# A change to a kernel

A Trainium2 kernel in raw Bass. Each change is traced through the code before it is run; then its result is given, and at the end why.

## The inputs

From the reference program:

~~~python
D_MODEL = 1024
BATCH = 1
SEQ = 2048
DEPTH = 1
CHUNK = 64
EPS = 1e-6
NEG = -1e30
A_HEADS = 8
A_KV_HEADS = 2
A_HEAD_DIM = 64
A_WINDOW = 128
A_WIN_CHUNKS = A_WINDOW // CHUNK
B_HEADS = 8
B_HEAD_DIM = 64
B_KV_RANK = 128
IDX_HEADS = 8
IDX_DIM = 64
TOPK_MAX = 256
Q_BLOCK = 128
REL_BUCKETS = 32
REL_MAX_DIST = 128
N_BIAS_HEADS = A_HEADS + B_HEADS
D_FF = ((-(-8 * D_MODEL // 3)) + 255) // 256 * 256
A_Q_W = A_HEADS * A_HEAD_DIM
A_KV_W = A_KV_HEADS * A_HEAD_DIM
B_Q_W = B_HEADS * B_HEAD_DIM
IDX_Q_W = IDX_HEADS * IDX_DIM
SPLITS = [A_Q_W, A_KV_W, A_KV_W, B_Q_W, B_KV_RANK, IDX_Q_W, IDX_DIM, IDX_HEADS, D_MODEL, D_MODEL]
D_IN = sum(SPLITS)
kernel_name = "hybrid_swa_sink_dsa_gated_trunk"
_drawn_inputs = setup_inputs
def setup_inputs(seed: int = 0) -> dict:
    key = jax.random.key(seed)
    ks = jax.random.split(key, 20)
    f32 = jnp.float32
    def nrm(k, shape, scale):
        return jax.random.normal(k, shape, f32) * scale
    def gain(k, shape):
        return 1.0 + 0.02 * jax.random.normal(k, shape, f32)
    return {
        "x": jax.random.normal(ks[0], (BATCH, SEQ, D_MODEL), f32),
        "norm1_g": gain(ks[1], (DEPTH, D_MODEL)),
        "w_in": nrm(ks[2], (DEPTH, D_MODEL, D_IN), D_MODEL ** -0.5),
        "rel_bias": nrm(ks[3], (REL_BUCKETS, N_BIAS_HEADS), 0.5),
        "sinks": nrm(ks[4], (DEPTH, A_HEADS), 0.5),
        "kv_norm_g": gain(ks[5], (DEPTH, B_KV_RANK)),
        "w_uk": nrm(ks[6], (DEPTH, B_KV_RANK, B_HEAD_DIM), B_KV_RANK ** -0.5),
        "w_uv": nrm(ks[7], (DEPTH, B_KV_RANK, B_HEAD_DIM), B_KV_RANK ** -0.5),
        "w_branch_a": nrm(ks[8], (DEPTH, A_Q_W, D_MODEL), A_Q_W ** -0.5),
        "w_branch_b": nrm(ks[9], (DEPTH, B_Q_W, D_MODEL), B_Q_W ** -0.5),
        "w_out": nrm(ks[10], (DEPTH, D_MODEL, D_MODEL), D_MODEL ** -0.5),
        "norm2_g": gain(ks[11], (DEPTH, D_MODEL)),
        "w_ffn_gate": nrm(ks[12], (DEPTH, D_MODEL, D_FF), D_MODEL ** -0.5),
        "w_ffn_up": nrm(ks[13], (DEPTH, D_MODEL, D_FF), D_MODEL ** -0.5),
        "w_ffn_down": nrm(ks[14], (DEPTH, D_FF, D_MODEL), D_FF ** -0.5),
        "norm_f_g": gain(ks[15], (D_MODEL,)),
    }
def setup_inputs(seed=0):
    import zlib
    import numpy as np
    out = dict(_drawn_inputs(seed))
    spreads = {}
    factors = {'norm1_g': 5.125, 'sinks': 8.0, 'kv_norm_g': 8.0, 'norm2_g': 3.851, 'norm_f_g': 2.862}
    for name, (base, spread) in spreads.items():
        noise = np.random.default_rng([zlib.crc32(name.encode()), seed]).standard_normal(out[name].shape)
        drawn = base * np.exp(spread * noise) if base else spread * noise
        out[name] = __import__('jax').numpy.asarray(drawn.astype(out[name].dtype))
    for name, factor in factors.items():
        out[name] = (out[name] * factor).astype(out[name].dtype)
    return out
~~~

## The kernel

This version passes the check below. Parts that the changes do not touch are left out, as marked.

~~~python
import numpy as np
import concourse.bass as bass
from concourse import mybir
from contextlib import ExitStack
P = 128
ROWS = 512
JT = ROWS // P
HEADS, HD = 8, 64
KVH = 2
NEG = -1e30
EPS = 1e-6
LOWEST = -3e38
# ... lines 13 to 20 left out
    def made(self, sem, key, by=1):
        self.now[sem.name] = self.now.get(sem.name, 0) + by
        self.seen[(sem.name, key)] = self.now[sem.name]
        return by
    def n(self, sem, key):
        return self.known.get((sem.name, key), 1)
def trunk_program(nc, io, known):
# ... lines 28 to 30 left out
    SEQ, D = x.shape[1], x.shape[2]
    DFF = io["w_ffn_gate"].shape[2]
    NB = SEQ // ROWS
    KT = D // P
# ... lines 35 to 40 left out
    n, made = C.n, C.made
    w_in = io["w_in"][0]
    COL = dict(aq=0, ak=512, av=640, bq=768, lat=1280, iq=1408, ikw=1920, gate=1992)
    with ExitStack() as ctx:
        top = (nc.sbuf_base + 63) // 64 * 64
        place = [top]
# ... lines 47 to 75 left out
        SS, SQA, SQB, SQC = (new(s, [P, JT], f32) for s in ("SS", "SQA", "SQB", "SQC"))
        CNT, NEED = (new(s, [P, JT], f32) for s in ("CNT", "NEED"))
# ... lines 78 to 139 left out
        XH = at("XH", [P, JT, D], f32, r1)
        X1 = at("X1", [P, JT, D], f32, r1 + 16384)
# ... lines 142 to 155 left out
        def sem(name):
            return ctx.enter_context(nc.semaphore(name))
# ... lines 158 to 168 left out
        var_ready, std_ready, rinv_ready = sem("var_ready"), sem("std_ready"), sem("rinv_ready")
# ... lines 170 to 185 left out
        gate_first = [[sem(f"gate_first{i}{s}") for s in "ab"] for i in range(2)]
        masked, negmax, probs, values_done = sem("masked"), sem("negmax"), sem("probs"), sem("values_done")
        x_copied, sink_ready, sums_whole = sem("x_copied"), sem("sink_ready"), sem("sums_whole")
        inverted, fold_set = sem("inverted"), sem("fold_set")
        pt_hi, pt_ready = sem("pt_hi"), sem("pt_ready")
        o_step, o_ready, ot_ready = sem("o_step"), sem("o_ready"), sem("ot_ready")
        sum_out, o_added, o_scaled, o_folded, o_last = (sem(s) for s in ("sum_out", "o_added", "o_scaled", "o_folded", "o_last"))
        sum_in, x_shifted = [sem(f"sum_in{i}") for i in range(2)], [sem(f"x_shifted{i}") for i in range(2)]
        oh_ready, os_ready = sem("oh_ready"), [sem(f"os_ready{s}") for s in range(2)]
        gated, merged, m_hi, m_split = sem("gated"), sem("merged"), sem("m_hi"), sem("m_split")
# ... lines 196 to 202 stand in the diff
        near_turned, near_hi, near_ready, near_valued = (sem(s) for s in ("near_turned", "near_hi", "near_ready", "near_valued"))
        near_copied, near_summed, near_inverted = sem("near_copied"), sem("near_summed"), sem("near_inverted")
        near_normed, near_kept = sem("near_normed"), sem("near_kept")
# ... lines 206 to 209 left out
        def bank(key):
            return PLACES[C.known.get(("place", key), 0)]
        def in_tiles(t):
            return t[:, :].rearrange("p (e q) -> p e q", e=4)
        def rows_bank(stage, b, half, j):
            return bank((*stage, b, half, j))
        def rows_job(stage, b, half, q, j):
            return (*stage, b, half, q) if j == JT - 1 else (*stage, b, half, q, j)
        def scores_bank(u, c):
            return bank(("lg", u)) if u[0:2] == (0, "b") else logits((u, c))
        def logits(key):
            return LP[C.known.get(("place", key), 0) // 2 % 2]
        def trans(key):
            return in_tiles(bank(key))
        def weights(w, rows, c0, width=P):
            return w[rows[0] * P:(rows[-1] + 1) * P, c0:c0 + width].rearrange("(k p) c -> p k c", p=P)
        def proj_jobs(b, kind, tiles, width=P):
            return [((kind, b, m), weights(w_in, range(KT), COL[kind] + m * P, width)) for m in range(tiles)]
# ... lines 228 to 269 left out
        PAIRS = JT * HEADS // 2
# ... lines 271 to 284 left out
        def first_at(b, kind, p):
            return all_groups(b).index((kind, p, 0))
        def end_at(b, kind, p):
            return all_groups(b).index(last_group(b, kind, p)[1:])
        def quad_end(b, kind, q):
            return end_at(b, kind, 2 * q + 1)
# ... lines 291 to 299 left out
        def mask_times(b):
            times = [first_at(b, "a", p) - 6 for p in range(PAIRS)] if b == 0 else []
            for p in range(PAIRS):
                steps = 2 * len(chunks_of(pair_heads(b, "b", p)[0][1]))
                for m in range(steps):
                    early = (steps - 1 - m) * len(groups(b, "b", p)) // steps
                    times.append(first_at(b, "b", p) - 4 - (early if p else (steps - 1 - m) * 2 // steps))
            return rising(times)
        def score_times(b):
            times = [first_at(b, "a", p) - 9 for p in range(PAIRS)] if b == 0 else []
            masks, ring, k = mask_times(b)[len(times):], 2 if b else 4, 0
            for p in range(PAIRS):
                for _, u, _ in pair_heads(b, "b", p):
                    for c, w in chunks_of(u):
                        count = len(halves(c, w))
                        for a in range(count):
                            late, soon = masks[k] - (3 if p else 2) - (count - 1 - a), masks[k] - 1
# ... lines 317 to 319 left out
        def exp_times(b):
            times = [first_at(b, "a", p) - 4 for p in range(PAIRS)] if b == 0 else []
            for p in range(PAIRS):
                i, count = first_at(b, "b", p), len(groups(b, "b", p))
                times += [i - (4 if count > 3 else 3), i - 2]
                if len(chunks_of(pair_heads(b, "b", p)[0][1])) > 1:
                    times += [i, i + (2 if count > 6 else 1)]
            return rising(times)
        def due(times, i):
            return sum(t == i for t in times)
        LASTQ = PAIRS // 2 - 1
        def sums_at(b, kind, q):
# ... lines 332 to 344 stand in the diff
            return 13 if NEAR_FIRST[q] % 4 == 1 else 12
        def pair_place(b, key):
            if b + 1 == NB or key[0] not in ("fg", "fu"):
# ... lines 348 to 350 left out
        def near_values_load(b, key):
            k, place = pair_place(b, key)
            for q in NEAR[k] if k is not None else ():
                if place == max(NEAR_FIRST[q], 0) // 2 + 3:
                    return q
            return None
        def near_load(b, key):
            if b + 1 == NB:
                return None
            if key == ("wo", b, 0, 0):
# ... lines 361 to 364 left out
            k, place = pair_place(b, key)
            for q in NEAR[k][1:] if k is not None else ():
                if place == NEAR_FIRST[q - 1] // 2 + 4:
# ... lines 368 to 403 left out
        def _(sp):
# ... lines 405 to 408 left out
            def load_constants():
# ... lines 410 to 413 left out
                for i, (dst, src) in enumerate(consts):
                    made(const_in, i, 16)
                    sp.dma_start(dst, src, allow_slow_non_contiguous=True).then_inc(const_in, 16)
# ... lines 417 to 429 left out
            def spill(key):
                kind, b, m = key
                rows = slice(b * ROWS, (b + 1) * ROWS)
                if kind == "iq" and m == 0 and b + 1 < NB:
                    sp.wait_ge(bank_full, n(bank_full, ("xt", b, KT - 1)))
# ... lines 435 to 485 left out
            def load_scores(b, j):
                w = width_of(b, j)
                made(sc_in, (b, j), 16)
                sp.dma_start(SCD[:, j, 0:w], io["scd"][b, j, :, 0:w]).then_inc(sc_in, 16)
# ... lines 490 to 493 left out
            def load_near(b, q):
# ... lines 495 to 497 left out
                elif b > 1:
                    sp.wait_ge(near_scored, n(near_scored, (b - 1, len(NEAR_FIRST) - 1)))
                made(near_in, (b, q), 64)
                keys = slice(b * ROWS + (j - 1) * P, b * ROWS + (j + 1) * P)
# ... lines 502 to 516 left out
                sp.wait_ge(ak_out, n(ak_out, (NB - 1, 1)))
                sp.wait_ge(ftab_out, 256)
                load_table(0, TABA, tab_in, 0)
                load_table(1, TABB, tabb_in, 0)
            def hand_sums(b, q):
                j, g = q // 2, q % 2
                sp.wait_ge(inverted, n(inverted, (b, "b", q)))
                made(sum_out, (b, q), 16)
                sp.dma_start(io["rsd"][b, j, 4 * g:4 * g + 4, :].rearrange("h r -> r h"), RS[:, j, 4 * g:4 * g + 4],
                             allow_slow_non_contiguous=True).then_inc(sum_out, 16)
            def load_sums(b, q):
                j, g = q // 2, q % 2
                sp.wait_ge(sum_out, n(sum_out, (b, q)))
                if q >= 2:
                    sp.wait_ge(o_scaled, n(o_scaled, (b, q - 2)))
                made(sum_in[q % 2], (b, q), 32)
                for s in range(2):
                    sp.dma_start(RR[q % 2][s * HD:(s + 1) * HD, :, :],
                                 io["rsd"][b, j, 4 * g:4 * g + 4, :].rearrange("(e s) r -> s e r", s=2)[s].partition_broadcast(HD)
                                 ).then_inc(sum_in[q % 2], 16)
            def shift_halves(b, q):
                sp.wait_ge(x_copied, n(x_copied, (b, "b", q)))
                if q >= 2:
                    sp.wait_ge(o_scaled, n(o_scaled, (b, q - 2)))
                made(x_shifted[q % 2], (b, q), 64)
                j, g = q // 2, q % 2
                for s in range(2):
                    own, other = (XV[q % 2][i * HD:(i + 1) * HD, :, :].rearrange("d (e s) r -> d e s r", s=2)[:, :, s, :]
                                  for i in (s, 1 - s))
                    r = slice(s * HD, (s + 1) * HD)
                    sp.dma_start(XZ[q % 2][r, :, :], other).then_inc(x_shifted[q % 2], 16)
                    sp.dma_start(OTB[r, 2 * g:2 * g + 2, j * P:(j + 1) * P], own).then_inc(x_shifted[q % 2], 16)
# ... lines 549 to 578 left out
            for i, (key, src) in enumerate(JOBS):
# ... lines 580 to 591 left out
                sp.dma_start(raw, src).then_inc(w_in_sem[i % 2], 16)
                if i == 1:
                    load_constants()
                b = key[2] if key[0] == "fd" else key[1]
                LAST = PARTS[-1][0]
# ... lines 597 to 604 stand in the diff
                        for s in range(2):
# ... lines 606 to 620 stand in the diff
                    q = near_values_load(b, key)
                    if q is not None:
                        if q == 0:
                            sp.wait_ge(bank_full, n(bank_full, ("x2t", b, 1, KT // 2 - 1)))
# ... lines 625 to 641 left out
                if key == ("fd", LAST, NB - 1, 1, len(PARTS[-1]) // 2 - 1):
                    for j in range(JT):
                        sp.wait_ge(y_ready, n(y_ready, (NB - 1, j)))
                        sp.dma_start(out[0, (NB - 1) * ROWS + j * P:(NB - 1) * ROWS + (j + 1) * P, :], X1[:, j, :]
# ... lines 646 to 649 left out
        def _(pool):
            def attend(b, first_job):
# ... lines 652 to 675 left out
                def lower_near(i):
                    u = units(b, "a")[i]
                    nc.gpsimd.tensor_scalar(NM[:, i % 4, :], MX[:, i % 4, :], -1.0, None, ALU.mult).then_inc(negmax, made(negmax, u))
# ... lines 679 to 691 left out
                def fold(q):
# ... lines 693 to 695 left out
                    nc.gpsimd.tensor_tensor(XZ[s][:, :, :], XZ[s][:, :, :], o, ALU.add).then_inc(o_added, made(o_added, (b, q)))
                    pool.wait_ge(o_added, n(o_added, (b, q)))
                    pool.wait_ge(sum_in[s], n(sum_in[s], (b, q)))
                    nc.gpsimd.tensor_tensor(o, XZ[s][:, :, :], RR[s][:, :, :], ALU.mult).then_inc(o_scaled, made(o_scaled, (b, q)))
# ... lines 700 to 720 left out
                for i in range(FIRST, len(all_groups(b)) + AFTER):
                    for kind, q in quads(b):
                        if i == (sums_at(b, kind, q) - 1 if b else quad_end(b, kind, q)):
                            whole_sums(kind, q)
                    for u in range(PAIRS // 2):
                        if b == 0 and i == first_at(b, "a", 2 * u + 1) - 6:
# ... lines 727 to 732 left out
                    while lowered[0] < len(lower_times) and lower_times[lowered[0]] <= i:
                        lower(lowered[0])
                        lowered[0] += 1
                        if lowered[0] == len(lower_times):
# ... lines 737 to 743 stand in the diff
            def split(i):
                src = JOBS[i][1]
                k, width = (src.shape[1], src.shape[2]) if src.shape[2] <= P else (SLOTS, P)
# ... lines 747 to 751 left out
                nc.gpsimd.tensor_scalar(hi, raw, 1.0, 1.0, ALU.mult, ALU.mult).then_inc(w_hi, 1)
                pool.wait_ge(w_hi, i + 1)
                nc.gpsimd.tensor_tensor(lo, raw, hi.bitcast(f32), ALU.subtract).then_inc(w_split, 1)
            def near_norm(b, q):
                j, hs = q // 2, slice(4 * (q % 2), 4 * (q % 2) + 4)
                pool.wait_ge(near_inverted, n(near_inverted, (b, q)))
# ... lines 758 to 767 stand in the diff
                if key[0] == "fu" and key[2] == 0:
                    scale_late(key[1])
                if key[0] != "br" or key[2] > 1:
# ... lines 771 to 781 stand in the diff
            job_no = [0]
            def take(kind, sem_, key, use):
                places = rings[kind][taken[kind] % len(rings[kind])]
# ... lines 785 to 790 left out
                C.seen[("place", use)] = places[0]
# ... lines 792 to 796 left out
            def job(mhi, mlo, release, ready=None, todo=None, owed=0, beside=None, ring="bank"):
# ... lines 798 to 813 left out
            def branch(b, m, s, beside=None):
# ... lines 815 to 817 left out
                for c in range(2):
# ... lines 819 to 829 left out
                    last.then_inc(bank_full, made(bank_full, ("br", b, m + c, s)))
            def rows(stage, b, shi, slo, part, ready, beside=iter(()), between=None):
                for half in range(D // ROWS):
                    dst = [take("bank" if half else "low", rows_added, (b, stage, half, j), (*stage, b, half, j)) for j in range(JT)]
                    count = len(part) // 2 - (2 if half and between else 0)
                    for q in range(count):
# ... lines 836 to 839 left out
                        for j in range(JT):
                            r = slice(j * P, (j + 1) * P)
                            for kk in range(2):
                                s = 2 * q + kk
                                if half == 0 and j == 0:
# ... lines 845 to 847 left out
                            if j == JT - 1 or q == len(part) // 2 - 1:
                                last.then_inc(bank_full, made(bank_full, rows_job(stage, b, half, q, j)))
                            if half and (q, j) >= (len(part) // 2 - 2, 2):
                                next(beside, None)
# ... lines 852 to 859 stand in the diff
                            hi, lo = (t[w][:, :, :].rearrange("p (k s) c -> p k (s c)", k=2) for t in (WHI, WLO))
                            for kk in range(2):
                                s = 2 * q + kk
                                last = three(dst[j][:, :], shi[:, s, r], slo[:, s, r], hi[:, kk, :], lo[:, kk, :],
# ... lines 864 to 870 stand in the diff
                for k in range(squares.shape[1]):
                    yield
                    pe.wait_ge(ready, n(ready, (*key[1:], k)))
# ... lines 874 to 878 left out
            for s in range(2):
                dst = take("bank", ftab_ready, s, ("ft", s))
# ... lines 881 to 956 left out
            def attend(b):
# ... lines 958 to 989 left out
                    dst = in_tiles(take("trans", pt_ready, (b, kind, p, g), (b, kind, p, g)))
# ... lines 991 to 999 left out
                def values(kind, p, g):
# ... lines 1001 to 1025 left out
                    dst = in_tiles(take("trans", ot_ready, (b, kind, j), ("on", b, kind, j)))
# ... lines 1027 to 1057 left out
            def near(b, part_no, h):
                for q in NEAR[part_no] if b < NB else ():
# ... lines 1060 to 1069 left out
                    for p, turn_after, value_after in ((2 * q, turn, value), (2 * q + 1, turn_next, near_last(q))):
# ... lines 1071 to 1078 left out
                        if since == value_after:
                            if p % 2 == 0:
                                near.bank = take("near_values", near_kept, (b, q), ("near v", b, q))
                                pe.wait_ge(near_v[q % 2], n(near_v[q % 2], (b, q)))
                            dst = near.bank[:, p % 2 * 2 * P:(p % 2 + 1) * 2 * P]
# ... lines 1084 to 1094 left out
            for b in range(NB):
                for _ in ahead[0] if b else attend(b):
                    pass
                for m in range(0, KT, 2):
                    for s in range(2):
                        if m or s:
                            branch(b, m, s)
                def turn(t):
# ... lines 1103 to 1111 stand in the diff
                            if j % 2 and k % 2:
                                last.then_inc(bank_full, made(bank_full, ("x2t", b, t, k // 2)))
                def first_gate():
# ... lines 1115 to 1117 left out
                    dst = take("pair", silu_ready, (b, 0), key)
                    pe.wait_ge(w_split, i + 1)
                    for t, s in [(0, s) for s in range(KT)] + [(1, s) for s in range(KT)]:
                        if (t, s) == (0, KT - 2):
# ... lines 1122 to 1126 left out
                        r = slice(2 * t * P, 2 * (t + 1) * P)
# ... lines 1128 to 1130 left out
                        last = nc.tensor.matmul(dst[:, r], WLO[i % 2][:, s, :], hi, start=False, stop=(s == KT - 1),
                                                skip_group_check=True)
                    last.then_inc(bank_full, made(bank_full, key))
                rows(("wo",), b, MGhi, MGlo, range(KT), m_split, between=lambda: turn(0))
# ... lines 1135 to 1154 left out
        def _(act):
# ... lines 1156 to 1177 left out
            for dst, src in consts:
                act.dma_start(dst, src, allow_slow_non_contiguous=True).then_inc(const_first, 16)
# ... lines 1180 to 1188 left out
            def root_rows(b):
                act.wait_ge(var_ready, n(var_ready, (b, 0)))
                nc.scalar.activation(SS[:, :], SS[:, :], ACT.Sqrt).then_inc(std_ready, made(std_ready, (b, 0)))
            for i, j in enumerate((0, 2)):
# ... lines 1193 to 1195 left out
                nc.scalar.activation(XSQ[:, :], XN[:, j, :], ACT.Square, accum_out=SS[:, j:j + 1]).then_inc(act_squared, 1)
# ... lines 1197 to 1200 left out
            act.wait_ge(rinv_ready, n(rinv_ready, "first"))
            for j in (1, 3):
                nc.scalar.activation(XN[:, j, :], XN[:, j, :], ACT.Copy, scale=SS[:, j:j + 1]).then_inc(act_scaled, 1)
# ... lines 1204 to 1215 left out
            def attend(b):
# ... lines 1217 to 1246 left out
                def x_copy(kind, q):
                    act.wait_ge(values_done, n(values_done, last_group(b, kind, 2 * q + 1)))
                    if b and q >= 2:
                        act.wait_ge(o_added, n(o_added, (b, q - 2)))
# ... lines 1251 to 1266 left out
                for i in range(FIRST, len(seq) + AFTER):
                    if i == 0:
                        yield
                    if 0 <= i < len(seq):
# ... lines 1271 to 1275 left out
                        nc.scalar.copy(PThi[r][:, 0:w, :], trans(key)[:, 0:w, :]).then_inc(pt_hi, made(pt_hi, key))
# ... lines 1277 to 1289 left out
            def load_gate(b, m, s):
                act.wait_ge(gated, n(gated, (b, m - 2, s)))
                act.dma_start(GL[:, m % 2, s, :], io["gates"][b, s * KT + m]).then_inc(gate_in[m % 2][s], 16)
# ... lines 1293 to 1297 left out
            def near(b, part_no, h):
                for q in NEAR[part_no] if b < NB else ():
# ... lines 1300 to 1308 left out
                    for p, after in ((2 * q, near_after(q)[1]), (2 * q + 1, near_after(q)[3])):
                        if since == after:
# ... lines 1311 to 1313 left out
                            nc.scalar.copy(NPhi[p % 2][:, :, :], in_tiles(bank(("near t", b, p)))).then_inc(near_hi, made(near_hi, (b, p)))
# ... lines 1315 to 1331 left out
            def counts(b):
# ... lines 1333 to 1342 left out
                def signs(j):
# ... lines 1344 to 1346 left out
                    nc.scalar.activation(mask_of(b)[:, j, 0:w], found_at(b, j)[:, 0:w], ACT.Sign, bias=THR[:, j:j + 1].bitcast(f32),
                                         scale=-1.0, accum_out=CNT[:, j:j + 1]).then_inc(tile_signed, made(tile_signed, (b, j)))
# ... lines 1349 to 1362 left out
            def project(b):
# ... lines 1364 to 1366 left out
                for k in range(KT):
                    act.wait_ge(bank_full, n(bank_full, ("xt", b, k)))
                    bk = bank(("xt", b, k))
                    nc.scalar.activation(HThi[:, k, :], bk[:, :], ACT.Copy, scale=G1[:, k:k + 1]).then_inc(h_hi, made(h_hi, (b, 0, k)))
# ... lines 1371 to 1443 left out
            for b in range(NB):
                if b == 0:
                    for r in range(2):
                        act.wait_ge(gate_out[r], 16 * NB * KT)
# ... lines 1448 to 1456 left out
                for e in range(ET):
                    if b and e == 0:
                        act.wait_ge(o_scaled, n(o_scaled, (b, LASTQ - 1)))
                    if b and e == 2:
                        act.wait_ge(o_last, n(o_last, b))
# ... lines 1462 to 1464 left out
                for m in range(KT):
# ... lines 1466 to 1471 left out
                    nc.scalar.copy(MGhi[:, m, :], bank(("br", b, m, 1))[:, :]).then_inc(m_hi, made(m_hi, (b, m)))
# ... lines 1473 to 1475 left out
                act.wait_ge(bank_full, n(bank_full, ("br", b, KT - 1, 1)))
                for j in range(JT):
# ... lines 1478 to 1480 left out
                    act.dma_start(X1[:, j, :], x[0, b * ROWS + j * P:b * ROWS + (j + 1) * P, :]).then_inc(xr_in[j], 16)
                def square(stage, half, j):
                    act.wait_ge(rows_added, n(rows_added, (b, stage, half, j)))
                    if last_square[0] is not None:
                        act.wait_ge(rows_squared, n(rows_squared, last_square[0]))
                    last_square[0] = (b, stage, half, j)
                    nc.scalar.activation(SQJ[:, :], X1[:, j, half * ROWS:(half + 1) * ROWS], ACT.Square,
                                         accum_out=(SQB if half else SQA)[:, j:j + 1]
                                         ).then_inc(rows_squared, made(rows_squared, last_square[0]))
                def root_row(stage, which, j):
                    act.wait_ge(rows_squared, n(rows_squared, (b, stage, 1, j)))
                    nc.scalar.activation(SS[:, j:j + 1], SQB[:, j:j + 1], ACT.Sqrt, bias=SQC[:, j:j + 1], scale=1.0 / D
# ... lines 1493 to 1498 left out
                def scale_row(j):
                    act.wait_ge(rinv_ready, n(rinv_ready, (b, 1, j)))
                    nc.scalar.activation(XH[:, j, ROWS:2 * ROWS], X1[:, j, ROWS:2 * ROWS], ACT.Copy, scale=SS[:, j:j + 1]
                                         ).then_inc(rows_normed[1], made(rows_normed[1], (b, j)))
                last_square = [None]
                look("wo")
                for j in range(JT):
                    square(("wo",), 0, j)
# ... lines 1507 to 1518 stand in the diff
                        bk = bank(("x2t", b, t, p))
                        for i, k in enumerate((2 * p, 2 * p + 1)):
                            last = nc.scalar.activation(H2hi[:, k, r], bk[:, 2 * i * P:2 * (i + 1) * P], ACT.Copy, scale=G2[:, k:k + 1])
                        last.then_inc(h_hi, made(h_hi, (b, 1, t, p)))
                for part_no, part in enumerate(PARTS):
                    for i in part:
# ... lines 1525 to 1532 left out
                        nc.scalar.copy(FFhi[:, i - part[0], :], bank(("fu", b, i))[:, :]).then_inc(ff_hi, made(ff_hi, (b, i)))
# ... lines 1534 to 1539 left out
                    if part is PARTS[-1]:
                        for half in range(D // ROWS):
                            if half and b + 1 == NB:
                                load_root(2)
                            elif half:
# ... lines 1545 to 1556 left out
        def _(dve):
# ... lines 1558 to 1561 left out
            def reciprocal_std(which, key, width):
# ... lines 1563 to 1567 left out
                nc.vector.reciprocal(RV[:, :], RV[:, :]).then_inc(rinv_ready, made(rinv_ready, which))
                dve.wait_ge(rinv_ready, n(rinv_ready, which))
            def scaled_rows(b):
# ... lines 1571 to 1575 left out
                nc.vector.reciprocal(SS[:, :], SS[:, :]).then_inc(rinv_ready, made(rinv_ready, (b, 0)))
                dve.wait_ge(rinv_ready, n(rinv_ready, (b, 0)))
# ... lines 1578 to 1581 left out
            def q_heads(b, kind, m):
                bk = full((kind, b, m))
                dst = Q[:, 2 * m:2 * m + 2, :] if kind == "iq" else QS[QUERIES.index((kind, b, m)) % 2]
                for s in range(2):
# ... lines 1586 to 1588 left out
                    nc.vector.scalar_tensor_tensor(dst[o, s, :], bk[r, :], SCALE, dst[r, s, :].bitcast(f32),
                                                   ALU.mult, ALU.subtract).then_inc(q_ready, made(q_ready, (b, kind, m, s)))
# ... lines 1591 to 1594 left out
            def search(b):
# ... lines 1596 to 1605 left out
                def count(some, threshold, op):
# ... lines 1607 to 1614 left out
                dve.wait_ge(topk_step, count(own, lambda j: 0.0, ALU.is_ge))
                if len(js) > 2:
                    yield
                dve.wait_ge(topk_step, count(others, lambda j: 0.0, ALU.is_ge))
# ... lines 1619 to 1647 left out
                dve.wait_ge(topk_step, count(others, lambda j: THR[:, j:j + 1].bitcast(f32), ALU.is_gt))
# ... lines 1649 to 1676 left out
            def attend(b):
# ... lines 1678 to 1738 left out
                def fold_last():
                    s, rows = LASTQ % 2, slice((JT - 1) * P, JT * P)
                    dve.wait_ge(x_copied, n(x_copied, (b, "b", LASTQ)))
# ... lines 1742 to 1745 left out
                    last.then_inc(o_folded, made(o_folded, b))
                    dve.wait_ge(o_folded, n(o_folded, b))
                    dve.wait_ge(sum_in[s], n(sum_in[s], (b, LASTQ)))
                    nc.vector.tensor_tensor(OTB[:, 2:4, rows], OTB[:, 2:4, rows], RR[s][:, :, :], ALU.mult
                                            ).then_inc(o_last, made(o_last, b))
# ... lines 1751 to 1838 left out
            def project(b):
                for k in range(KT):
                    bk = bank(("xt", b, k))
                    dve.wait_ge(h_hi, n(h_hi, (b, 0, k)))
                    nc.vector.scalar_tensor_tensor(HTlo[:, k, :], bk[:, :], G1[:, k:k + 1], HThi[:, k, :].bitcast(f32),
                                                   ALU.mult, ALU.subtract).then_inc(h_split, made(h_split, (b, 0, k)))
# ... lines 1845 to 1922 left out
            nc.vector.reciprocal(SS[:, :], SS[:, :]).then_inc(rinv_ready, made(rinv_ready, "first"))
            dve.wait_ge(rinv_ready, n(rinv_ready, "first"))
# ... lines 1925 to 1931 left out
            for b in range(NB):
# ... lines 1933 to 1942 left out
                def finish_rows(b, js):
                    if js[0] == 0:
                        dve.wait_ge(gf_in, n(gf_in, b))
                        dve.wait_ge(std_ready, n(std_ready, (b, 2, JT - 1)))
                        nc.vector.reciprocal(SS[:, :], SS[:, :]).then_inc(rinv_ready, made(rinv_ready, (b, 2, JT - 1)))
                        dve.wait_ge(rinv_ready, n(rinv_ready, (b, 2, JT - 1)))
# ... lines 1949 to 1951 left out
                for m, s in BRANCHES:
# ... lines 1953 to 1956 left out
                    dve.wait_ge(bank_full, n(bank_full, ("br", b, m, s)))
# ... lines 1958 to 1964 left out
                    nc.vector.tensor_tensor(bk[:, :], bk[:, :], GL[:, m % 2, s, :], ALU.mult).then_inc(gated, made(gated, (b, m, s)))
# ... lines 1966 to 1972 left out
                def add_row(stage, before, half, q, j):
                    dve.wait_ge(bank_full, n(bank_full, rows_job(stage, b, half, q, j)))
                    if before is None:
                        dve.wait_ge(xr_in[j], n(xr_in[j], b))
                    else:
                        dve.wait_ge(rows_added, n(rows_added, (b, before, half, j)))
                    c = X1[:, j, half * ROWS:(half + 1) * ROWS]
                    nc.vector.tensor_tensor(c, rows_bank(stage, b, half, j)[:, :], c, ALU.add
                                            ).then_inc(rows_added, made(rows_added, (b, stage, half, j)))
                def half_mean(stage, which):
                    dve.wait_ge(rows_squared, n(rows_squared, (b, stage, 0, JT - 1)))
                    nc.vector.tensor_scalar(SQC[:, :], SQA[:, :], 1.0 / D, EPS, ALU.mult, ALU.add
                                            ).then_inc(var_ready, made(var_ready, (b, which)))
                def inverse(which, j):
                    dve.wait_ge(std_ready, n(std_ready, (b, which, j)))
                    nc.vector.reciprocal(SS[:, j:j + 1], SS[:, j:j + 1]).then_inc(rinv_ready, made(rinv_ready, (b, which, j)))
                look("wo")
                for j in range(JT):
                    add_row(("wo",), None, 0, KT // 2 - 1, j)
                look("wo", None, 1)
                half_mean(("wo",), 1)
                def scale_half(j):
                    inverse(1, j)
                    dve.wait_ge(rinv_ready, n(rinv_ready, (b, 1, j)))
                    nc.vector.tensor_scalar(XH[:, j, 0:ROWS], X1[:, j, 0:ROWS], SS[:, j:j + 1], None, ALU.mult
                                            ).then_inc(rows_normed[0], made(rows_normed[0], (b, j)))
                def lower_half(t, p):
                    r = slice(2 * t * P, 2 * (t + 1) * P)
                    dve.wait_ge(h_hi, n(h_hi, (b, 1, t, p)))
                    bk = bank(("x2t", b, t, p))
                    for i, k in enumerate((2 * p, 2 * p + 1)):
                        last = nc.vector.scalar_tensor_tensor(H2lo[:, k, r], bk[:, 2 * i * P:2 * (i + 1) * P], G2[:, k:k + 1],
                                                              H2hi[:, k, r].bitcast(f32), ALU.mult, ALU.subtract)
                    last.then_inc(h_split, made(h_split, (b, 1, t, p)))
                for j in range(2):
# ... lines 2008 to 2019 stand in the diff
                    lower_half(1, p)
                before = ("wo",)
                for part_no, part in enumerate(PARTS):
                    for h in range(-1, 4):
                        near(b + 1, part_no, h)
                    for i in part:
# ... lines 2026 to 2028 left out
                        nc.vector.tensor_tensor(bk[:, :], bk[:, :], SL[:, i % 2, :], ALU.mult
# ... lines 2030 to 2040 left out
                    for half in range(D // ROWS):
                        if half == 0 or part is not PARTS[-1]:
                            look("fd", part, half)
                        if half and part is PARTS[-1]:
# ... lines 2045 to 2053 left out
                if b + 1 == NB:
                    dve.wait_ge(gf_in, n(gf_in, b))
                    for j in range(JT):
                        inverse(2, j)
                        dve.wait_ge(rinv_ready, n(rinv_ready, (b, 2, j)))
# ... lines 2059 to 2066 left out
def _constants():
# ... lines 2068 to 2074 left out
    half = P // 2
# ... lines 2076 to 2108 left out
~~~

## The check

Each version is built for the chip and then run in the instruction-level simulator with its race detector on. The run must end, and the outputs must be finite and agree with the reference within bounds. A version can fail by a data race, a semaphore race, a deadlock, NaN or inf, wrong values, a read of memory that it has not written, or a refusal by the build. The simulator fills memory that was never written with NaN and refuses most reads of bytes that still belong to an earlier tile.

## Change 1, to the kernel above

~~~diff
--- before.py
+++ after.py
@@ -196,7 +196,7 @@
         silu_ready, ff_ready, ff_hi, ff_split = (sem(s) for s in ("silu_ready", "ff_ready", "ff_hi", "ff_split"))
         rows_added, rows_squared = sem("rows_added"), sem("rows_squared")
         rows_normed = [sem(f"rows_normed{i}") for i in range(2)]
-        late_normed = sem("late_normed")
+        late_normed, last_normed = sem("late_normed"), sem("last_normed")
         gf_in, y_ready = sem("gf_in"), sem("y_ready")
         near_in, near_v = sem("near_in"), [sem(f"near_v{i}") for i in range(2)]
         near_scored, near_masked, near_negmax, near_probs = (sem(s) for s in ("near_scored", "near_masked", "near_negmax", "near_probs"))
@@ -332,13 +332,13 @@
             if b == 0:
                 return quad_end(b, kind, q) + 2
             count = len(groups(b, kind, 2 * q + 1))
-            return first_at(b, kind, 2 * q + 1) + (4 if count > 6 else 3 if count > 4 else 1)
+            return first_at(b, kind, 2 * q + 1) + (3 if count > 6 else 2 if count > 4 else 0)
         FIRST = -9
         AFTER = 10
         NEAR = [(0, 1, 2), (3, 4, 5), (6, 7)]
         NEAR_FIRST = (1, 7, 13, -1, 5, 11, -1, 5)
         def near_after(q):
-            return (2, 6, 9, 8) if NEAR_FIRST[q] % 4 == 1 else (3, 7, 10, 9)
+            return (2, 7, 9, 8) if NEAR_FIRST[q] % 4 == 1 else (3, 7, 10, 9)
         def near_sums(q):
             return 3 if NEAR_FIRST[q] % 4 == 1 else 5
         def near_last(q):
@@ -597,8 +597,9 @@
                 if key == ("br", b, 1, 1):
                     for q in range(LASTQ - 1) if b else ():
                         hand_sums(b, q)
-                        load_sums(b, q)
                         shift_halves(b, q)
+                        if q < LASTQ - 2:
+                            load_sums(b, q)
                     last = units(b, "b")[-1]
                     sp.wait_ge(masked, n(masked, (last, chunks_of(last)[-1][0])))
                     for m in range(2):
@@ -606,15 +607,16 @@
                             made(gate_first[m][s], b, 16)
                             sp.dma_start(GL[:, m, s, :], io["gates"][b, s * KT + m]).then_inc(gate_first[m][s], 16)
                     if b:
+                        load_sums(b, LASTQ - 2)
                         hand_sums(b, LASTQ - 1)
-                        load_sums(b, LASTQ - 1)
                         shift_halves(b, LASTQ - 1)
                         hand_sums(b, LASTQ)
+                        load_sums(b, LASTQ - 1)
                         load_sums(b, LASTQ)
                 if b + 1 < NB:
-                    if key[0] == "br" and key[3] and key[2] < KT:
+                    if key[0] == "br" and (key[3] == 0 and key[2] > 1 or key[2:] == (KT - 1, 1)):
                         sp.wait_ge(bank_full, n(bank_full, ("br", b, 0, 0)))
-                        load_scores(b + 1, key[2] // 2)
+                        load_scores(b + 1, key[2] // 2 - 1 + key[3])
                     q = near_load(b, key)
                     if q is not None:
                         load_near(b + 1, q)
@@ -737,7 +739,7 @@
                             split(first_job)
                             split(first_job + 1)
                     for q in range(LASTQ) if b else ():
-                        if i == quad_end(b, "b", q) + 5:
+                        if i == min(quad_end(b, "b", q) + 9, quad_end(b, "b", LASTQ) + 4):
                             fold(q)
                     if 0 <= i - end_at(b, "b", free) - 2 < ET:
                         split_low(i - end_at(b, "b", free) - 2)
@@ -758,10 +760,9 @@
                 nc.gpsimd.tensor_tensor(NLG[q % 2][:, :, :], NLG[q % 2][:, :, :], RS[:, j, hs].unsqueeze(2).to_broadcast([P, 4, BAND]),
                                         ALU.mult).then_inc(near_normed, made(near_normed, (b, q)))
             def scale_late(b):
-                for j in (2, 3):
-                    pool.wait_ge(rinv_ready, n(rinv_ready, (b, 1, j)))
-                    nc.gpsimd.tensor_scalar(XH[:, j, :], X1[:, j, :], SS[:, j:j + 1], 1.0, ALU.mult, ALU.mult
-                                            ).then_inc(late_normed, made(late_normed, (b, j)))
+                pool.wait_ge(rinv_ready, n(rinv_ready, (b, 1, 2)))
+                nc.gpsimd.tensor_scalar(XH[:, 2, :], X1[:, 2, :], SS[:, 2:3], 1.0, ALU.mult, ALU.mult
+                                        ).then_inc(late_normed, made(late_normed, (b, 2)))
             for i, (key, _) in enumerate(JOBS):
                 if key[0] == "br" and key[2:] == (1, 0):
                     attend(key[1], i)
@@ -771,11 +772,11 @@
                     split(i)
                 k, place = pair_place(key[1], key)
                 for q in NEAR[k] if k is not None else ():
-                    if place == (NEAR_FIRST[q] + near_after(q)[1]) // 2:
+                    if place == (NEAR_FIRST[q] + near_sums(q) + 2) // 2:
                         near_norm(key[1] + 1, q)
         @block.tensor
         def _(pe):
-            rings = dict(bank=[(0,), (1,), (2,), (3,)], pair=[(0,), (1,), (2,)], values=[(0,)], trans=[(1,), (2,), (3,)],
+            rings = dict(bank=[(0,), (1,), (2,), (3,)], pair=[(0,), (1,), (2,), (3,)], values=[(0,)], trans=[(1,), (2,), (3,)],
                          low=[(4,), (5,), (6,), (7,)], logits=[(4, 5), (6, 7)], near_scores=[(4, 5)], near_turn=[(6,)],
                          near_values=[(7,)])
             taken, owner = {kind: 0 for kind in rings}, {}
@@ -852,8 +853,8 @@
                     if count < len(part) // 2:
                         i = job_no[0]
                         job_no[0] += 2
-                        for q, j in [(count, 0), (count, 1), (count + 1, 0), (count + 1, 1),
-                                     (count, 2), (count, 3), (count + 1, 2), (count + 1, 3)]:
+                        for q, j in [(count, 0), (count, 1), (count, 2), (count + 1, 0), (count + 1, 1),
+                                     (count, 3), (count + 1, 2), (count + 1, 3)]:
                             if j == 0:
                                 pe.wait_ge(w_split, i + 1 + q - count)
                             w, r = (i + q - count) % 2, slice(j * P, (j + 1) * P)
@@ -864,7 +865,7 @@
                                              False, s == len(part) - 1)
                             if q > count or j == JT - 1:
                                 last.then_inc(bank_full, made(bank_full, rows_job(stage, b, half, q, j)))
-                            if (q, j) == (count, JT - 1):
+                            if (q, j) == (count + 1, 2):
                                 between()
             def square_sums(key, squares, ready, release):
                 dst = take("logits", *release, key)[:, 0:ROWS]
@@ -1103,9 +1104,11 @@
                     dst = [take("low", h_split, (b, 1, t, p), ("x2t", b, t, p)) for p in range(KT // 2)]
                     for j in (2 * t, 2 * t + 1):
                         for k in range(KT):
-                            if t == 0 and k % 4 == 0:
+                            if j < 2 and k % 4 == 0:
                                 pe.wait_ge(rows_normed[k // 4], n(rows_normed[k // 4], (b, j)))
-                            if t and k == 0:
+                            if j == 3 and k % 4 == 0:
+                                pe.wait_ge(last_normed, n(last_normed, (b, k // 4)))
+                            if j == 2 and k == 0:
                                 pe.wait_ge(late_normed, n(late_normed, (b, j)))
                             c = k % 2 * 2 * P + j % 2 * P
                             last = nc.tensor.transpose(dst[k // 2][:, c:c + P], XH[:, j, k * P:(k + 1) * P], IDENT[:, :])
@@ -1507,12 +1510,18 @@
                 look("wo", None, 1)
                 load_root(1)
                 for t in range(2):
-                    for j in (2 * t, 2 * t + 1):
+                    for j in (range(3), (3,))[t]:
                         square(("wo",), 1, j)
                         root_row(("wo",), 1, j)
-                    if t == 0:
-                        scale_row(0)
-                        scale_row(1)
+                        if j == 1:
+                            scale_row(0)
+                            scale_row(1)
+                        if j == 3:
+                            act.wait_ge(rinv_ready, n(rinv_ready, (b, 1, j)))
+                            for half in range(2):
+                                c = slice(half * ROWS, (half + 1) * ROWS)
+                                nc.scalar.activation(XH[:, j, c], X1[:, j, c], ACT.Copy, scale=SS[:, j:j + 1]
+                                                     ).then_inc(last_normed, made(last_normed, (b, half)))
                     r = slice(2 * t * P, 2 * (t + 1) * P)
                     for p in range(KT // 2):
                         act.wait_ge(bank_full, n(bank_full, ("x2t", b, t, p)))
@@ -2008,12 +2017,12 @@
                     add_row(("wo",), None, 1, KT // 2 - 1, j)
                 for j in range(2):
                     scale_half(j)
+                add_row(("wo",), None, 1, KT // 2 - 1, 2)
                 lower_half(0, 0)
                 lower_half(0, 1)
-                add_row(("wo",), None, 1, KT // 2 - 1, 2)
+                inverse(1, 2)
                 lower_half(0, 2)
                 add_row(("wo",), None, 1, KT // 2 - 1, 3)
-                inverse(1, 2)
                 lower_half(0, 3)
                 inverse(1, 3)
                 for p in range(KT // 2):
~~~

### Trace

1. The hunks in order.
 - Semaphore `last_normed` is new.
 - `sums_at` for b>0 moves one step earlier (3/2/0).
 - `near_after` returns 7 in place of 6 in its second place.
 - On SP, `load_sums` moves after `shift_halves`, is skipped for q = LASTQ-2, and is issued later. `load_sums(b, LASTQ - 1)` comes after `hand_sums(b, LASTQ)`.
 - `load_scores` gets new keys.
 - `fold(q)` on Pool moves from +5 to `min(quad_end + 9, quad_end(LASTQ) + 4)`.
 - `scale_late` keeps only row 2.
 - The `near_norm` place is rewritten, and the `pair` ring gains bank 3.
 - The last two weight tiles of `rows` are reordered and `between()` comes later.
 - `turn` waits on `last_normed` for j = 3, ACT scales row 3, and DVE reorders `add_row`/`inverse`.

2. Does `near_norm` move? Old place: (NEAR_FIRST + 6)//2 with NEAR_FIRST = 1 gives 3; the new one, (1+3+2)//2, gives 3. For 7: 6 and 6. For -1: (-1+7)//2 = 3 and (-1+5+2)//2 = 3. The places are unchanged, while the turn at step 7 is one later than before. Closed as far as printed; the near bodies are left out.

3. Are all four scores still loaded? Keys (3,0), (5,0), (7,0) give 3//2-1 = 0, 1, 2, and (7,1) gives 3-1+1 = 3. Every j occurs once, in order.

4. Row 3 path. Can the new order of `rows` and `turn(0)` lock up? PE issues (count,0), (count,1), (count,2), (count+1,0), (count+1,1), (count,3), (count+1,2), then `between()`. The `bank_full` increments keep their old order. ACT now squares j = 2 before its x2t copies. That needs `rows_added` for (1,2), which DVE makes before `lower_half(0, 0)`, from a bank that PE fills before `between()`. Row 3 needs (count+1,3), issued after `turn(0)`. DVE reaches `add_row` 3 after `lower_half(0, 2)`, and ACT reaches row 3 after all t = 0 copies. No cycle.

5. Who writes XH[:, 3, :] before `turn(1)` reads it? ACT writes two halves, each with `made(last_normed, (b, half))`, after `rinv_ready` (b,1,3). PE waits `last_normed` (b, k // 4) at k = 0 and 4. SS[:, 3] comes from `inverse(1, 3)`. Row 2 still comes from Pool with `late_normed`. The ACT operands are SBUF with a per-partition scale, which is legal. Other waiters on `late_normed` (b,3) would be in unprinted lines.

6. SP sums. PAIRS = 4*8//2 = 16, so LASTQ = 7. The loop runs q = 0..5 and loads sums for q = 0..4 only. Then SP executes `sp.wait_ge(masked, n(masked, (last, ...)))` for the last chunk of the last unit (pair 15), the gate loads, and only then `load_sums(b, 5)`. Before the change, load 5 stood ahead of that wait. Question: does Pool need sums 5 before `masked` can reach that value?

7. Pool's `fold(5)` contains `pool.wait_ge(sum_in[s], n(sum_in[s], (b, q)))`. It is placed at i = min(quad_end(5)+9, quad_end(7)+4). A group carries four tiles (`e=4`), so a pair of heads over 16 key tiles would make 8 groups, which fits the `count > 6` threshold; `groups` itself is left out. Take b = 3 and let E = quad_end(5). Pairs 12 and 13 take E+1..E+16, pair 14 starts at E+17 and pair 15 at E+25. `fold(5)` then falls at E+9, since quad_end(7)+4 = E+36.

8. When does the last mask come? `mask_times` gives pair 15, m = steps-1: first_at - 4 = E+21. Pair 14's last mask is at E+13. The score for pair 15's last chunk lies between masks[k]-4 and masks[k]-1 (`late`, `soon`), about E+17..E+20.

9. Can those be reached with Pool stopped at E+9? Pool runs `lower(lowered[0])` in the same loop. Its list must be non-empty for b > 0, since finishing it triggers `split(first_job)`. Only "b" units exist there, as the times lists add "a" only for `b == 0`. `lower_near` shows the form: it makes `negmax` for a unit. The maximum of pair 14's second unit is known only after its mask at about E+13, so that lower comes after E+9 in Pool's program. Pool is in order and stands in `fold(5)`.

10. Following the stop: without `negmax`, ACT cannot do pair 14's exponentials (around E+13..E+19). PE then has no probabilities to transpose for pair 14's groups, near E+17, ahead of its scores for pair 15's last chunk. So the mask at E+21 is never made, SP never passes its `masked` wait, `load_sums(b, 5)` is never issued, and Pool never leaves `fold(5)`. The cycle closes: Pool → SP → mask → PE → ACT → Pool. The bodies of `lower`, exp and the mask step are left out; the placement comes from the printed time functions.

11. Does b = 1 also stop? With 8 key tiles a pair has 4 groups, so first_at(15) = E+13 and the last mask is at E+9. Pool runs that iteration's lowers before the fold. Pair 14 starts at E+9, so its lowers can precede. Block 1 can pass. With 6 groups in b = 2, the last mask is at E+15 against the fold at E+9, so the cycle may already close there.

12. Was the old order safe? Old `fold(5)` stood at E+5 but its load came before the `masked` wait. Only load 6 stood behind it, with `fold(6)` at quad_end(6)+5. In block 3 the last mask is at quad_end(6)+9-4, the same step. So the move of load 5 is what creates the cycle, and the delay to +9 is too small for long pairs.

13. A second place: `sum_out`. `hand_sums(b, 6)`, `shift_halves(b, 6)` and `hand_sums(b, 7)` are now issued before `load_sums(b, 6)` waits `sum_out` at the value for 6. Two DMAs may thus be in flight on one semaphore. The Trainium skill's DMA page warns that a later DMA's early engine completions can fill an earlier DMA's count, so this wait does not prove that row group 6 landed. The wait between them is `inverted` (b,7), and no printed line makes that follow `sum_out` 6. This is a possible semaphore race from block 1 on. Whether two DMAs issued on SP are held apart by the detector is not shown; `load_scores` on `sc_in` is issued the same way.

14. The remaining `sum_in` order holds: parity 0 is 0,2,4,6 and parity 1 is 1,3,5,7, each load after `o_scaled` (b, q-2). The reorder of `fold` keeps `o_added` ahead of `x_copy(q+2)` where two quads exceed 9 groups. Adding bank 3 to `pair` uses a bank that `bank` already manages through `take`.

15. Weighing: the SP/Pool cycle follows on every schedule once the long blocks are reached. The `sum_out` sharing is earlier in time but only possible, depending on how completion order is judged. The forecast is a hang in a late block, with a semaphore race as the main alternative.

Verdict before the run: it deadlocks (chance of passing: 17 in 100).

### Result

The version failed with a semaphore race.

~~~text
SemaphoreRace: SP (I-1024) waits for semaphore $200 sum_out >= 112, which can be met by SP (I-1014) (incremented it to 112) and also by SP (I-1022) (incremented it to 128): on hardware the wait may pass after either.
~~~

## Trying a fix

Step 13 found this: `load_sums(1, 6)` waits `sum_out` for 112, seven increments of 16, while `hand_sums(1, 7)` can already raise it to 128. Issue `load_sums(b, LASTQ - 1)` first. Steps 6 to 12 likely hide a cycle too, so load 5 returns ahead of `masked`.

~~~diff
--- before.py
+++ after.py
@@ -599,6 +599,5 @@
                         hand_sums(b, q)
                         shift_halves(b, q)
-                        if q < LASTQ - 2:
-                            load_sums(b, q)
+                        load_sums(b, q)
                     last = units(b, "b")[-1]
                     sp.wait_ge(masked, n(masked, (last, chunks_of(last)[-1][0])))
@@ -608,9 +607,8 @@
                             sp.dma_start(GL[:, m, s, :], io["gates"][b, s * KT + m]).then_inc(gate_first[m][s], 16)
                     if b:
-                        load_sums(b, LASTQ - 2)
                         hand_sums(b, LASTQ - 1)
                         shift_halves(b, LASTQ - 1)
+                        load_sums(b, LASTQ - 1)
                         hand_sums(b, LASTQ)
-                        load_sums(b, LASTQ - 1)
                         load_sums(b, LASTQ)
                 if b + 1 < NB:
~~~

Every `hand_sums` after the first in a block now follows the wait on the one before it, so no later increment can meet that wait. Load 5 needs only `sum_out` beyond what `shift_halves(b, 5)` already waited for, and `fold(5)` no longer depends on the last mask. The shifts still precede the loads. The risk left is a fault elsewhere in the change, in the near steps, the `pair` ring or row 3, whose bodies are partly left out. Chance of passing: 72 in 100.

The patched version passed the check.

The pass confirms that waiting for each hand before the next cures the race; the patched version was not run on a chip. It gives up overlap between hands 6 and 7, and the later place of load 5. That second move rests on a guess at left-out lines: the race did not need it, and no run tested it alone or showed the hang. Giving each hand in flight its own semaphore, for example two taken by `q % 2`, would also remove the race and keep hand 7 ahead of load 6.

## Why change 1 failed

The deciding rule is in the message, and the Trainium skill's DMA page agrees: with two DMAs in flight on one semaphore, a later DMA's engine increments can fill the earlier one's count. A chip is therefore exposed too: the load could read `rsd` rows of quad 6 before they land. Before the change, `load_sums` waited for each hand before the next was issued.

The trace in hindsight. Step 13 found the exact pair, but called it "a possible semaphore race", and step 15 ranked it below the hang as "only possible". It left open "Whether two DMAs issued on SP are held apart by the detector", although the DMA page it cited says completion is not FIFO per issuing engine. Its comparison with `sc_in` was no excuse: the waits on `sc_in` are not printed. Its "The wait between them is `inverted` (b,7)" leaves out the waits of `shift_halves(b, 6)` on `x_copied` and `o_scaled`; no printed line puts either behind the completion of hand 6, so the finding stands. Computing the two values for block 1 would have shown an intermediate value awaited with a later increment possibly in flight, earlier than any stop in block 2 or 3.

The hang of steps 6 to 12 was neither shown nor ruled out: the failing run reported the race of block 1, and the patched version does not have the cycle as traced. Its loop loads quads 0 to 5 before the `masked` wait, and only quads 6 and 7 stay behind it. The chain passes through bodies left out, so step 15's "on every schedule" claimed too much. Step 12's "Only load 6 stood behind it" leaves out load 7, which is not for a Pool fold: Pool folds `range(LASTQ)`, and `fold_last` on DVE uses quad 7.

Two smaller slips did not bear on the result. Step 2's "For 7: 6 and 6" takes the wrong branch: 7 % 4 is 3, so the places are (7 + 7)//2 = 7 and (7 + 5 + 2)//2 = 7, still unchanged. Step 4's "The `bank_full` increments keep their old order" holds only among the rows: row 2's increment now comes before those of `turn(0)`, where it came after them.

To carry over. When a reordering moves a second DMA that increments a semaphore ahead of the wait for the first one's cumulative value, compute both values and look for something that completes the first before the second is issued; issue order on one queue does not.
